# A change to a kernel

A Trainium2 kernel in raw Bass. Each change is traced through the code before it is run; then its result is given, and at the end why.

## The inputs

From the reference program:

~~~python
D_MODEL = 1024
BATCH = 1
SEQ = 512
DEPTH = 2
DEC_BATCH = 8
DEC_SEQ = 8
PAST_LEN = 256
PAGE_SIZE = 128
N_META = 16
N_EVEN = (DEPTH + 1) // 2
N_ODD = DEPTH // 2
A_HEAD_DIM = 64
A_HEADS = (D_MODEL // 2) // A_HEAD_DIM
A_KV_HEADS = 2
IDX_HEADS = 4
IDX_DIM = 64
TOPK_MAX = 256
META_BONUS = 1e30
Q_BLOCK = 128
ROPE_THETA = 500000.0
ROPE_FRAC = 4
DN_DK = 128
DN_DV = 128
DN_HEADS = (D_MODEL // 2) // DN_DV
CONV_W = 4
HG_DK = 128
HG_HEADS = D_MODEL // HG_DK
HG_DV = D_MODEL // HG_HEADS
CHUNK = 64
D_FF = 4 * D_MODEL
A_Q_W = A_HEADS * A_HEAD_DIM
A_KV_W = A_KV_HEADS * A_HEAD_DIM
IDX_Q_W = IDX_HEADS * IDX_DIM
DN_QK_W = DN_HEADS * DN_DK
DN_V_W = DN_HEADS * DN_DV
CONV_DIM = 2 * DN_QK_W + DN_V_W
EVEN_SPLITS = (A_Q_W, A_KV_W, A_KV_W, IDX_Q_W, IDX_DIM, IDX_HEADS, CONV_DIM, DN_HEADS, DN_HEADS, DN_V_W)
EVEN_IN = A_Q_W + 2 * A_KV_W + IDX_Q_W + IDX_DIM + IDX_HEADS + CONV_DIM + 2 * DN_HEADS + DN_V_W
EVEN_OUT = A_Q_W + DN_V_W
HG_F = HG_HEADS * HG_DK
~~~

The reference program's inputs, by name, type and shape:

~~~text
x_prompt: float32 [1, 512, 1024]
x_sample: float32 [8, 8, 1024]
cache_k: float32 [1, 20, 128, 2, 64]
cache_v: float32 [1, 20, 128, 2, 64]
cache_ik: float32 [1, 20, 128, 64]
state_conv: float32 [1, 8, 3, 1536]
state_delta: float32 [1, 8, 4, 128, 128]
state_hgrn: float32 [1, 8, 8, 128, 128]
page_table: int32 [8, 2]
meta: float32 [16, 1024]
ln_mix: float32 [2, 1024]
ln_ffn: float32 [2, 1024]
ln_final: float32 [1024]
w_in_e: float32 [1, 1024, 3148]
w_out_e: float32 [1, 1024, 1024]
dn_conv: float32 [1, 4, 1536]
dn_a_log: float32 [1, 4]
dn_dt_bias: float32 [1, 4]
dn_norm: float32 [1, 128]
w_in_o: float32 [1, 1024, 4096]
w_out_o: float32 [1, 1024, 1024]
hg_lb: float32 [2, 1024]
hg_norm: float32 [1, 128]
w_up: float32 [2, 1024, 4096]
w_down: float32 [2, 4096, 1024]
~~~

## The kernel

This version passes the check below. Parts that the changes do not touch are left out, as marked.

~~~python
from contextlib import ExitStack
import numpy as np
import concourse.bass as bass
from concourse import mybir
F32 = mybir.dt.float32
F32R = mybir.dt.float32r
I32 = mybir.dt.int32
ALU = mybir.AluOpType
ACT = mybir.ActivationFunctionType
AX = mybir.AxisListType
P = 128
D = 1024
KT = D // P
NS, QS = 8, 8
SAMP = NS * QS
META = 16
HEAD = SAMP + META
SEQ = 512
T = HEAD + SEQ
HALF = T // 2
NT = 1 + SEQ // P
PAST, PAGE = 256, 128
NPG = PAST // PAGE
NPOOL = 20
GROUP = 8
SLOTS = 4
A_HEADS, KVH, HD = 8, 2, 64
IDX_HEADS = 4
DNH = 4
HGH = 8
CONV_W = 4
NSEG = NS + 1
# ... lines 33 to 36 left out
U_EVEN, U_OUT_E, U_FFN, U_ODD, U_OUT_O = 24, 8, 64, 32, 8
VUNITS = 8
UNITS = U_EVEN + U_OUT_E + U_FFN + U_ODD + U_OUT_O + U_FFN
# ... lines 40 to 42 left out
ROWS = [HEAD] + [P] * (NT - 1)
COL0 = [0] + [HEAD + P * i for i in range(NT - 1)]
LEVELS = 7
HLEVELS = 6
HC = 64
# ... lines 48 to 62 left out
    cos, sin = np.ones((P, T)), np.zeros((P, T))
# ... lines 64 to 68 left out
    seg = np.full(P, -1)
    seg[:SAMP] = np.arange(SAMP) // QS
    seg[SAMP:HEAD] = NS
    same = (seg[:, None] == seg[None, :]) & (seg[:, None] >= 0)
# ... lines 73 to 104 left out
    at, cols = {}, 0
    for n, v in parts.items():
        at[n] = (cols, v.shape[1])
        cols += v.shape[1]
    return np.concatenate([v.astype(np.float32) for v in parts.values()], axis=1), at, keep.astype(np.float32)
def hybrid_step(nc, x, consts, keep, at, w, wsmall, vecs, stconv, sdelta, shgrn, kpages, ikpages, vpages, ptab,
                y, krows, vrows, ikrows, convo_p, convo_s, delta_p, delta_s, hgrn_p, hgrn_s):
    ctx = ExitStack()
    with ctx:
        def sb(name, shape, dt=F32):
            return ctx.enter_context(nc.sbuf_tensor(name, shape, dt))
        def sem(name):
            return ctx.enter_context(nc.semaphore(name))
        ps = ctx.enter_context(nc.psum_tensor("ps", [P, 8, 512], F32))
# ... lines 119 to 123 left out
        x_lo, hid, _, wsp, x_hi = overlay(("x_lo", [P, KT, T], F32R), ("hid", [P, 2, GROUP, T], F32R),
                                          ("gap", [P, NARENA - NX - NSPLIT - 2 * GROUP * T], F32),
                                          ("wsp", [P, 2, 2, KT * P], F32R), ("x_hi", [P, KT, T], F32R))
# ... lines 127 to 131 left out
        vec = sb("vec", [P, vecs.shape[1]])
        sq = sb("sq", [P, 2, T])
        rn = sb("rn", [P, T])
# ... lines 135 to 138 left out
        def C(name):
            a, n = at[name]
            return cst[:, a:a + n]
        def region(a, *dims):
            n = int(np.prod(dims))
            assert a + n <= NARENA, (a, dims)
            v = arena[:, a:a + n]
            if len(dims) == 1:
                return v
            if len(dims) == 2:
                return v.rearrange("p (a b) -> p a b", a=dims[0])
            return v.rearrange("p (a b c) -> p a b c", a=dims[0], b=dims[1])
        V_LN = 0
        V_CONV = 40
        V_DN, V_HGN = 88, 89
# ... lines 154 to 156 left out
        lbv = sb("lbv", [P, 2, 8])
        proj = region(0, 24, T)
# ... lines 159 to 163 left out
        S = {}
        def sg(name):
            if name not in S:
                S[name] = sem(name)
            return S[name]
# ... lines 169 to 175 left out
            def link(ins, name=None):
                s_ = sg(name) if name else chain
                counts[s_.name] = counts.get(s_.name, 0) + 1
                ins.then_inc(s_, 1)
                eng.wait_ge(s_, counts[s_.name])
            return link
        dlink = linker(nc.vector, dve_chain)
        alink = linker(nc.scalar, act_chain)
# ... lines 184 to 214 left out
        def act_root(dst, sums, scale, bias, logs, roots):
            nc.scalar.activation(pairs(dst), sums, ACT.Ln, scale=scale, bias=bias).then_inc(sg(logs), 1)
            counts[logs] = counts.get(logs, 0) + 1
            nc.scalar.wait_ge(sg(logs), counts[logs])
            nc.scalar.activation(dst, dst, ACT.Exp, scale=-0.5).then_inc(sg(roots), 1)
# ... lines 220 to 225 left out
                    mm = nc.tensor.matmul(ps[:, 6 + e, 0:HALF], C("ones"), sq[:, k % 2, e * HALF:(e + 1) * HALF],
                                          start=(k == 0), stop=(k == KT - 1))
# ... lines 228 to 238 left out
        def act_x_hi(src, k, ready, n):
            nc.scalar.wait_ge(sg(ready), n)
            nc.scalar.activation(x_hi[:, k, :], src[:, k, :], ACT.Copy).then_inc(sg("x_hi"), 1)
        split_count = [0]
        def dve_x_lo(src, k):
            split_count[0] += 1
            nc.vector.wait_ge(sg("x_hi"), split_count[0])
            nc.vector.tensor_tensor(x_lo[:, k, :], src[:, k, :], x_hi[:, k, :].bitcast(F32), ALU.subtract)\
                .then_inc(sg("x_split"), 1)
# ... lines 248 to 258 left out
        def pe_unit(base, per, i, j, x, first=None):
# ... lines 260 to 286 left out
        def act_dense(groups, u0, dst, func, more=True):
# ... lines 288 to 296 left out
        def dve_w_los(groups, u0, more=True):
# ... lines 298 to 329 left out
        def act_ffn(n, u0, more=True):
# ... lines 331 to 338 left out
        def dve_ffn(n, u0, more=True):
# ... lines 340 to 373 left out
        G_BETA, G_G, G_IW, G_A, G_B, G_C, G_ED = range(7)
# ... lines 375 to 479 left out
                    mm = nc.tensor.matmul(ps[:, 2 * (n % 2) + e, 0:HALF], C("ones"),
                                          sq[:, n % 2, e * HALF:(e + 1) * HALF], start=True, stop=True)
# ... lines 482 to 487 left out
        xflat = xn.rearrange("p k t -> p (k t)")
# ... lines 489 to 494 left out
        X = [region(512 * t, 4, P) for t in range(NT)]
# ... lines 496 to 506 left out
        def bank(b, R=P, C_=P):
# ... lines 508 to 541 left out
                    mm = nc.tensor.transpose(bank(0, R)[:, hd], kT(hd, t), C("ident"))
# ... lines 543 to 668 left out
        sp_st = sb("sp_st", [P, 2, 4, P])
# ... lines 670 to 683 left out
                mm = nc.tensor.transpose(bank(1, HEAD)[:, hd], rT[:, hd, 0:HEAD], C("ident"))
# ... lines 685 to 690 left out
                        nc.tensor.matmul(bank(1, R)[:, hd], ct[:, 8 + hd, COL0[t]:COL0[t] + R], C("ident"),
                                         start=True, stop=False)
# ... lines 693 to 737 left out
        def act_gdn_scan():
            for t in range(NT):
# ... lines 740 to 747 left out
                for hd in range(DNH):
                    ins = nc.scalar.activation(vnew[0:R, hd, :], bank(2, R)[:, hd], ACT.Copy,
                                               scale=G(G_BETA)[0:R, t, hd:hd + 1])
                ins.then_inc(sg("sc_vn"), 1)
        def dve_gdn_scan(link):
# ... lines 753 to 755 left out
            for t in range(NT):
# ... lines 757 to 772 left out
                for hd in range(DNH):
                    ins = nc.vector.scalar_tensor_tensor(out=sp_st[:, (t + 1) % 2, hd, :], in0=sp_st[:, t % 2, hd, :],
# ... lines 775 to 779 left out
        def gate_norm(eng, nh, o, z, nv, tag, base_bank):
            if eng == "act":
                for n in range(nh):
                    if n == 0:
                        nc.scalar.wait_ge(*o["ready"])
                    if n >= 2:
                        nc.scalar.wait_ge(sg(tag + "_mm"), n - 1)
                    nc.scalar.activation(sq[:, n % 2, :], o["v"](n), ACT.Square).then_inc(sg(tag + "_sq"), 1)
                    nc.scalar.wait_ge(sg(tag + "_mm"), n + 1)
                    if n:
                        nc.scalar.wait_ge(sg(tag + "_x"), n)
                    act_root(rn[:, :], ps[:, base_bank:base_bank + 2, 0:HALF], 1.0 / P, C("eps"), tag + "_ln",
                             tag + "_rt")
                    if n:
                        act_x_hi(xn, KT - nh + n - 1, tag + "_out", n)
                act_x_hi(xn, KT - 1, tag + "_out", nh)
                return
            if eng == "pe":
                for n in range(nh):
                    nc.tensor.wait_ge(sg(tag + "_sq"), n + 1)
                    if n:
                        nc.tensor.wait_ge(sg(tag + "_ln"), n)
                    for e in range(2):
                        mm = nc.tensor.matmul(ps[:, base_bank + e, 0:HALF], C("ones"),
                                              sq[:, n % 2, e * HALF:(e + 1) * HALF], start=True, stop=True)
                    mm.then_inc(sg(tag + "_mm"), 1)
                return
            for n in range(nh):
                nc.vector.wait_ge(sg(tag + "_rt"), n + 1)
                dlink(nc.vector.scalar_tensor_tensor(out=o["v"](n), in0=o["v"](n), scalar=vec[:, nv:nv + 1],
                                                     in1=rn[:, :], op0=ALU.mult, op1=ALU.mult), tag + "_x")
                nc.vector.tensor_tensor(xn[:, KT - nh + n, :], o["v"](n), z(n), ALU.mult).then_inc(sg(tag + "_out"), 1)
                if n:
# ... lines 813 to 823 stand in the diff
        sc, wk, gt, eq, cum = [region(2608 + 512 * n, 512) for n in range(5)]
        rel = [region(2608 + 2560 + 512 * n, 512) for n in range(2)]
# ... lines 826 to 828 left out
        best = sb("best", [P, 8])
        cnt = sb("cnt", [P, 2])
        SEL = [(t, ROWS[t], P * t) for t in range(1, NT)] + [(0, SAMP, PAST + SAMP)]
        def pool_sample_queries():
# ... lines 833 to 837 left out
            for s in range(NS):
                c = slice(QS * s, QS * (s + 1))
                ins = nc.gpsimd.tensor_copy(iqpad[:, :, s, c], proj[:, IQ0:IQ0 + 2, c])
# ... lines 841 to 909 left out
                link(nc.vector.tensor_tensor_scan(c_, C("one")[v].to_broadcast([R, W - a]), e_, 0.0,
                                                  ALU.mult, ALU.add))
# ... lines 912 to 941 left out
        on = region(2608 + 2 * T + 1280, 512)
# ... lines 943 to 957 left out
        def pe_logits(n):
            it = ITEMS[n]
            W = width(it)
# ... lines 961 to 999 left out
                mm = nc.tensor.transpose(ps[0:K, tb, tc:tc + P], lm[n % 2][:, c:c + K], C("ident"))
# ... lines 1001 to 1040 left out
                    mm = nc.tensor.transpose(ps[:, 7, P * u:P * (u + 1)], on[:, P * u:P * (u + 1)], C("ident"))
            else:
                mm = nc.tensor.transpose(ps[0:HD, 7, 0:P], on[:, 0:HD], C("ident"))
# ... lines 1044 to 1059 left out
        def dve_attention(link):
            for n in range(len(ITEMS) + 2):
                if n < len(ITEMS):
                    it = ITEMS[n]
                    W = width(it)
# ... lines 1065 to 1073 left out
                if 1 <= n <= len(ITEMS):
# ... lines 1075 to 1081 left out
                    if it[0] == "p" and it[1] == 4:
                        ins = nc.vector.tensor_copy(pT[m % 2][:, 4, :], ps[:, 5, P:2 * P])
# ... lines 1084 to 1101 left out
        def act_attention():
            for n in range(len(ITEMS) + 2):
# ... lines 1104 to 1127 left out
                if n - 2 in DONE:
# ... lines 1129 to 1135 left out
                    for e in range(2):
                        if it[0] == "s":
                            g, a = it[1:]
                            src = ps[0:HD, 7, 0:P].rearrange("p (s h q) -> p h s q", s=4, h=4)[:, e::2]
                            dst = xn[HD * e:HD * (e + 1), 2 * g:2 * g + 2, 32 * a:32 * (a + 1)]\
                                .rearrange("p h (s q) -> p h s q", s=4)
                        else:
                            src = ps[0:HD, 7, 0:P].rearrange("p (h q) -> p h q", h=8)[:, e::2]
                            dst = xn[HD * e:HD * (e + 1), 0:4, SAMP:HEAD]
# ... lines 1145 to 1160 stand in the diff
        def pe_values5():
            for j in range(VUNITS):
                a, q = j // 4, j % 4
                nc.tensor.wait_ge(w_lo, Units.values + j + 1)
                nc.tensor.wait_ge(bank_free, Units.values + 2)
                wh, wl = wsp[:, j % 2, 0, :], wsp[:, j % 2, 1, :]
                for t in range(NT):
                    if a and q == 0 and v_bank(a, t) < NT:
                        nc.tensor.wait_ge(sg("v_out"), v_bank(a, t) + 1)
# ... lines 1170 to 1177 left out
        def act_values5():
            for j in range(VUNITS):
# ... lines 1180 to 1182 left out
                if q == 3:
                    nc.scalar.wait_ge(w_used, Units.values + j + 1)
                    for t in range(NT):
                        nc.scalar.activation(v5[0:ROWS[t], t, 512 * a:512 * (a + 1)], ps[0:ROWS[t], v_bank(a, t), :],
                                             ACT.Copy).then_inc(sg("v_out"), 1)
# ... lines 1188 to 1191 left out
        def blocks(v, l):
            b = 1 << l
            return v[:, FROM[l]:T].rearrange("p (n o b) -> p n o b", o=2, b=b)
        NL = HLEVELS + 1
        def ends(v):
            out = []
            for a, n, c in ((0, NS, QS), (SAMP, 1, META), (HEAD, SEQ // HC, HC)):
# ... lines 1199 to 1431 stand in the diff
                    sp.wait_ge(w_lo, SLOTS * i + (SLOTS * a + s + 1))
                    sp.dma_start(ring[:, s, :], w[SLOTS * i + (SLOTS * (a + 1) + s)]).then_inc(w_in[s], 16)
        block = ctx.enter_context(nc.Block())
        @block.sync
        def _(sp):
            sp.dma_start(h[:, :, :], x).then_inc(x_in, 16)
            for s in range(SLOTS):
                sp.dma_start(ring[:, s, :], w[s]).then_inc(w_in[s], 16)
            sp_weights(sp, 0, U_EVEN // SLOTS)
            sp.wait_ge(sg("pt_in"), 16)
            sp.wait_ge(w_used, U_EVEN)
            for s in range(NS):
                for g in range(NPG):
                    pg = sp.value_load(pt_sb[0:1, NPG * s + g:NPG * s + g + 1], min_val=0, max_val=NPOOL - 1)
                    c = slice(PAGE * g, PAGE * (g + 1))
                    sp.dma_start(kp[:, s, c], kpages[pg]).then_inc(sg("pages_in"), 16)
# ... lines 1448 to 1454 stand in the diff
            sp.wait_ge(sg("hs_out0"), 16 * (HGH // 2))
            sp.wait_ge(sg("hs_out1"), 16 * (HGH // 2))
            sp.wait_ge(sg("hp_out"), 16)
        @block.gpsimd
        def _(pool):
            pool.dma_start(pt_sb[:, :], ptab).then_inc(sg("pt_in"), 16)
            pool.wait_ge(w_used, U_EVEN)
# ... lines 1462 to 1480 left out
            pool.wait_ge(sg("sc_s"), NT)
            pool.dma_start(delta_s, st).then_inc(sg("state_out"), 16)
# ... lines 1483 to 1489 stand in the diff
            act.dma_start(vec[:, :], vecs).then_inc(const_in, 16)
            act.dma_start(wsm, wsmall).then_inc(small_in, 16)
# ... lines 1492 to 1511 left out
            gate_norm("act", DNH, O_E, z_e, V_DN, "ge", 6)
            act_out(Units.out_e)
            act_norm(1)
            act_ffn(0, Units.ffn0)
            act_norm(2)
            act.wait_ge(sg("state_out"), 32)
# ... lines 1518 to 1530 stand in the diff
            act_norm(4)
        @block.vector
        def _(dve):
            dve.wait_ge(const_in, 32)
            dlink(nc.vector.memset(mx[:, :], 0.0), "bank_free")
            dlink(nc.vector.memset(mx[:, :], 0.0), "bank_free")
# ... lines 1537 to 1557 left out
            dve_ffn(0, Units.ffn0)
            dve_norm(2, xn)
            dve_w_los(3, Units.odd)
            for j in range(VUNITS - 2):
                dve_w_lo(Units.values, VUNITS, 0, j + 2)
# ... lines 1563 to 1575 stand in the diff
            dve_norm(4, xn)
        @block.tensor
        def _(pe):
# ... lines 1579 to 1591 left out
            pe_dense(1, Units.out_e, 1)
            pe_norm(1)
            pe_ffn(0, Units.ffn0)
            pe_norm(2)
            pe_dense(3, Units.odd, 3)
# ... lines 1597 to 1604 stand in the diff
            pe_norm(4)
def unit_columns():
# ... lines 1607 to 1622 left out
def kernel(x_prompt, x_sample, cache_k, cache_v, cache_ik, state_conv, state_delta, state_hgrn, page_table,
# ... lines 1624 to 1627 left out
    A = np.asarray
# ... lines 1629 to 1632 left out
    table, at, keep = constant_table()
# ... lines 1634 to 1641 left out
    lb = A(hg_lb)
# ... lines 1643 to 1647 left out
        cols(lb[0]), cols(lb[1])], axis=1)
    ins = {
# ... lines 1650 to 1672 left out
    for name, shape in outs.items():
        args[name] = nc.dram_tensor("out_" + name, shape, F32, kind="ExternalOutput").ap()
    hybrid_step(nc, at=at, **args)
# ... lines 1676 to 1693 left out
~~~

## The check

Each version is built for the chip and then run in the instruction-level simulator with its race detector on. The run must end, and the outputs must be finite and agree with the reference within bounds. A version can fail by a data race, a semaphore race, a deadlock, NaN or inf, wrong values, a read of memory that it has not written, or a refusal by the build. The simulator fills memory that was never written with NaN and refuses most reads of bytes that still belong to an earlier tile.

## Change 1, to the kernel above

~~~diff
--- before.py
+++ after.py
@@ -813,11 +813,8 @@
                     dve_x_lo(xn, KT - nh + n - 1)
             dve_x_lo(xn, KT - 1)
         O_E = {"ready": (sg("sc_ob"), NT), "v": lambda n: oT[:, n, :]}
-        O_O = {"ready": (sg("hp_ob"), SEQ // HC), "v": lambda n: region(0, HGH, T)[:, n, :]}
         def z_e(n):
             return proj[:, Z0 + n, :]
-        def z_o(n):
-            return proj[:, 16 + n, :]
         bias = [None] + [region(o, HEAD + P * i) for i, o in ((1, 0), (2, 208), (3, 544), (4, 1008))]
         sbias = region(1600, PAST + HEAD)
         ebias = region(1936, 2, PAST + HEAD)
@@ -1145,16 +1142,21 @@
                         ins = nc.scalar.activation(dst, src, ACT.Copy)
                     ins.then_inc(sg("mix_a"), 1)
         v5 = region(24 * T, NT, HGH * P)
-        kd5 = region(24 * T + 5120, NT, HGH * P)
-        at5 = region(24 * T + 10240, HGH, NT, P)
-        hmask = region(24 * T + 15360, NSEG, P)
+        HB = 24 * T + NT * HGH * P
+        at5 = [region(HB + NT * P * e, NT, P) for e in range(2)]
+        kd5 = region(HB + 2 * NT * P, NT, P)
+        hsp = region(HB + 3 * NT * P, SEQ // HC, P)
+        HC0 = HB + 3 * NT * P + SEQ // HC * P
+        hmask = region(HC0, NSEG, P)
+        kkall = region(HC0 + NSEG * P, HGH, T)
+        hst = [region(HC0 + NSEG * P + HGH * T + NS * P * e, NS, P) for e in range(2)]
+        qe = region(HC0 + NSEG * P + HGH * T + 2 * NS * P, T)
         xt = [xn[:, k, :] for k in range(KT)]
-        cb, lg, kk, dd, ee, kdT = xt[0], xt[1], xt[2], xt[3], (xt[4], xt[5]), xt[6]
+        cb, dd, ee, kdT = (xt[0], xt[1]), (xt[2], xt[3]), (xt[4], xt[5]), (xt[6], xt[7])
         xe = [sq[:, 0, :], sq[:, 1, :]]
-        hst = [xflat[:, 4 * T + 1024 * e:4 * T + 1024 * (e + 1)].rearrange("p (s c) -> p s c", s=NS) for e in range(2)]
-        hp_st = [xflat[:, 1024 * e:1024 * (e + 1)].rearrange("p (h c) -> p h c", h=HGH) for e in range(2)]
+        hp_fin = sp_st.rearrange("p a h c -> p (a h) c")
         oT5 = region(0, HGH, T)
-        ecl = sb("ecl", [P, HGH, NSEG + SEQ // HC])
+        ecl = sb("ecl", [P, 2, NSEG + SEQ // HC])
         FROM = [0, 0, 0, SAMP, HEAD, HEAD]
         def v_bank(a, t):
             return (NT * a + t) % 8
@@ -1199,233 +1201,299 @@
                 w_ = v[:, a:a + n * c].rearrange("p (n c) -> p n c", c=c)
                 out.append((w_, w_[:, :, c - 1:c]))
             return out
+        PERIODS = range(HGH + 2)
+        def dec_no(hd, l):
+            return NL * hd + 1 + l
         def act_hgrn():
             nc.scalar.wait_ge(sg("lb_diff"), 1)
-            alink(nc.scalar.activation(lbv[:, :, :], lbv[:, :, :], ACT.Sigmoid), "lb")
+            nc.scalar.wait_ge(sg("v_out"), 2 * NT)
+            nc.scalar.activation(lbv[:, :, :], lbv[:, :, :], ACT.Sigmoid).then_inc(sg("lb"), 1)
             for hd in range(HGH):
+                nc.scalar.activation(kkall[:, hd], proj[:, hd, :], ACT.Sigmoid, scale=-1.0)\
+                    .then_inc(sg("hg_sig"), 1)
+                nc.scalar.activation(proj[:, hd, :], proj[:, hd, :], ACT.Sigmoid).then_inc(sg("hg_sig"), 1)
+            nc.scalar.preload_act_table_set("natural_log_exp_and_others")
+            act_front_ln(0)
+            act_decay(dec_no(0, -1), 0)
+            for hd in PERIODS:
+                for l in range(NL):
+                    if hd < HGH and l < HLEVELS:
+                        act_decay(dec_no(hd, l), FROM[l])
+                    if 0 <= hd - 1 < HGH:
+                        act_hgrn_post(hd - 1, l)
+                    if l == 1 and 0 <= hd - 2:
+                        nc.scalar.wait_ge(sg("go_mm"), hd - 1)
+                        act_root(rn[:, :], ps[:, 6:8, 0:HALF], 1.0 / P, C("eps"), "go_ln", "go_rt")
+                    if l == 3 and hd + 1 < HGH:
+                        act_front_ln(hd + 1)
+                    if l == 5:
+                        if hd + 1 < HGH:
+                            act_decay(dec_no(hd + 1, -1), 0)
+                        if hd < HGH:
+                            if hd:
+                                nc.scalar.wait_ge(sg("hg_done"), hd)
+                            nc.scalar.activation(qe, cb[hd % 2], ACT.Exp).then_inc(sg("hg_qe"), 1)
+        def act_front_ln(hd):
+            nc.scalar.wait_ge(sg("hg_f"), hd + 1)
+            nc.scalar.activation(proj[:, hd, :], proj[:, hd, :], ACT.Ln).then_inc(sg("hg_ln"), 1)
+        def act_decay(i, a):
+            nc.scalar.wait_ge(sg("hg_dif"), i + 1)
+            if i >= 2:
+                nc.scalar.wait_ge(sg("hg_mul"), i - 1)
+            nc.scalar.activation(ee[i % 2][:, a:T], dd[i % 2][:, a:T], ACT.Exp).then_inc(sg("hg_exp"), 1)
+        def act_hgrn_post(hd, l):
+            if l == 0:
+                nc.scalar.wait_ge(sg("hg_kt"), hd + 1)
                 if hd:
-                    nc.scalar.wait_ge(sg("hg_done"), hd)
-                    nc.scalar.wait_ge(sg("hg_kdt"), hd)
-                nc.scalar.activation(kk, proj[:, hd, :], ACT.Sigmoid, scale=-1.0).then_inc(sg("hg_sig"), 1)
-                nc.scalar.activation(lg, proj[:, hd, :], ACT.Sigmoid).then_inc(sg("hg_sig"), 1)
-                nc.scalar.wait_ge(sg("hg_f"), hd + 1)
-                nc.scalar.activation(lg, lg, ACT.Ln).then_inc(sg("hg_ln"), 1)
-                for e in range(HLEVELS + 2):
-                    n = (HLEVELS + 2) * hd + e
-                    if e == 1:
-                        nc.scalar.wait_ge(sg("hg_cb"), hd + 1)
-                        nc.scalar.activation(lg, cb, ACT.Exp).then_inc(sg("hg_ecb"), 1)
-                        continue
-                    i = (HLEVELS + 1) * hd + (0 if e == 0 else e - 1)
-                    nc.scalar.wait_ge(sg("hg_dif"), i + 1)
-                    if i >= 2:
-                        nc.scalar.wait_ge(sg("hg_mul"), i - 1)
-                    a = 0 if e == 0 else FROM[e - 2]
-                    nc.scalar.activation(ee[i % 2][:, a:T], dd[:, a:T], ACT.Exp).then_inc(sg("hg_exp"), 1)
-                nc.scalar.wait_ge(sg("hg_kt"), hd + 1)
-                nc.scalar.activation(kd5[:, 1:NT, P * hd:P * (hd + 1)],
-                                     ps[:, 4, :].rearrange("p (t c) -> p t c", t=4), ACT.Copy)
-                nc.scalar.activation(kd5[0:HEAD, 0, P * hd:P * (hd + 1)], ps[0:HEAD, 5, 0:P], ACT.Copy)\
-                    .then_inc(sg("hg_kdt"), 1)
+                    nc.scalar.wait_ge(sg("hp_kv"), hd)
+                nc.scalar.activation(kd5[:, 1:NT, :], ps[:, 4, :].rearrange("p (t c) -> p t c", t=4), ACT.Copy)
+                nc.scalar.activation(kd5[0:HEAD, 0, :], ps[0:HEAD, 5, 0:P], ACT.Copy).then_inc(sg("hg_kdt"), 1)
+            if l == 2:
+                nc.scalar.wait_ge(sg("hs_o"), hd + 1)
+                nc.scalar.activation(oT5[:, hd, 0:HEAD], ps[:, 5, 0:HEAD], ACT.Copy).then_inc(sg("hs_ob"), 1)
+            if l == 6:
+                nc.scalar.wait_ge(sg("hp_o"), hd + 1)
+                nc.scalar.activation(oT5[:, hd, HEAD:T], ps[:, 4, :], ACT.Copy).then_inc(sg("hp_ob"), 1)
+                nc.scalar.wait_ge(sg("hp_ob"), hd + 1)
+                if hd:
+                    nc.scalar.wait_ge(sg("go_x"), hd)
+                nc.scalar.activation(rn[:, :], oT5[:, hd, :], ACT.Square).then_inc(sg("go_sq"), 1)
         def pool_hgrn():
-            nc.gpsimd.memset(at5, 0.0).then_inc(sg("hg_zero"), 1)
+            for e in range(2):
+                nc.gpsimd.memset(at5[e], 0.0).then_inc(sg("hg_zero"), 1)
+            pool_dif_end(0)
             for hd in range(HGH):
-                nc.gpsimd.wait_ge(sg("hg_cb"), hd + 1)
-                i = (HLEVELS + 1) * hd
-                if i:
-                    nc.gpsimd.wait_ge(sg("hg_exp"), i)
-                for (w_, l_), (o_, _) in zip(ends(cb), ends(dd)):
-                    ins = nc.gpsimd.tensor_tensor(o_, l_.to_broadcast(list(w_.shape)), w_, ALU.subtract)
-                ins.then_inc(sg("hg_dif"), 1)
                 for l in range(HLEVELS):
-                    nc.gpsimd.wait_ge(sg("hg_exp"), i + l + 1)
+                    i = dec_no(hd, l)
+                    nc.gpsimd.wait_ge(sg("hg_exp"), i - 1)
                     b = 1 << l
-                    c_, d_ = blocks(cb, l), blocks(dd, l)
+                    c_, d_ = blocks(cb[hd % 2], l), blocks(dd[i % 2], l)
                     mid = c_[:, :, 0, b - 1:b].to_broadcast([P, c_.shape[1], b])
                     nc.gpsimd.tensor_tensor(d_[:, :, 0, :], mid, c_[:, :, 0, :], ALU.subtract)
                     nc.gpsimd.tensor_tensor(d_[:, :, 1, :], c_[:, :, 1, :], mid, ALU.subtract)\
                         .then_inc(sg("hg_dif"), 1)
+                    if l == 3:
+                        if hd:
+                            nc.gpsimd.wait_ge(sg("hs_kv"), hd)
+                        nc.gpsimd.tensor_tensor(hmask[0:HEAD], v5[0:HEAD, 0:1, P * hd:P * (hd + 1)]
+                                                .to_broadcast([HEAD, NSEG, P]),
+                                                C("seg")[0:HEAD, :].rearrange("p (s o) -> p s o", o=1)
+                                                .to_broadcast([HEAD, NSEG, P]), ALU.mult).then_inc(sg("hs_vm"), 1)
+                if hd + 1 < HGH:
+                    pool_dif_end(hd + 1)
+        def pool_dif_end(hd):
+            i = dec_no(hd, -1)
+            nc.gpsimd.wait_ge(sg("hg_cb"), hd + 1)
+            if i >= 2:
+                nc.gpsimd.wait_ge(sg("hg_exp"), i - 1)
+            for (w_, l_), (o_, _) in zip(ends(cb[hd % 2]), ends(dd[i % 2])):
+                ins = nc.gpsimd.tensor_tensor(o_, l_.to_broadcast(list(w_.shape)), w_, ALU.subtract)
+            ins.then_inc(sg("hg_dif"), 1)
+        def dve_front_f(hd):
+            nc.vector.wait_ge(sg("hg_sig"), 2 * hd + 2)
+            nc.vector.tensor_scalar(kkall[:, hd], kkall[:, hd], lbv[:, 1, hd:hd + 1], None, ALU.mult)
+            nc.vector.tensor_scalar(proj[:, hd, :], proj[:, hd, :], lbv[:, 1, hd:hd + 1], lbv[:, 0, hd:hd + 1],
+                                    ALU.mult, ALU.add).then_inc(sg("hg_f"), 1)
+        def dve_front_scan(hd):
+            nc.vector.wait_ge(sg("hg_ln"), hd + 1)
+            if hd >= 2:
+                nc.vector.wait_ge(sg("hg_qe"), hd - 1)
+                nc.vector.wait_ge(sg("hg_dif"), NL * (hd - 1))
+            nc.vector.tensor_tensor_scan(cb[hd % 2], C("sin"), proj[:, hd, :], 0.0, ALU.mult, ALU.add)\
+                .then_inc(sg("hg_cb"), 1)
+        def dve_front_kd(hd):
+            i = dec_no(hd, -1)
+            nc.vector.wait_ge(sg("hg_exp"), i + 1)
+            nc.vector.wait_ge(sg("hg_f"), hd + 1)
+            if hd >= 2:
+                nc.vector.wait_ge(sg("hg_kt"), hd - 1)
+            nc.vector.tensor_tensor(kdT[hd % 2], kkall[:, hd], ee[i % 2], ALU.mult).then_inc(sg("hg_mul"), 1)
+        def dve_level(hd, l):
+            n, i = NL * hd + l, dec_no(hd, l)
+            nc.vector.wait_ge(sg("hg_exp"), i + 1)
+            if n >= 2:
+                nc.vector.wait_ge(sg("hg_g"), xe_reader(hd, l))
+            e_, x_ = blocks(ee[i % 2], l), blocks(xe[l % 2], l)
+            nc.vector.tensor_tensor(x_[:, :, 0, :], blocks(kkall[:, hd], l)[:, :, 0, :], e_[:, :, 0, :], ALU.mult)
+            nc.vector.tensor_tensor(x_[:, :, 1, :], blocks(proj[:, 8 + hd, :], l)[:, :, 1, :], e_[:, :, 1, :],
+                                    ALU.mult).then_inc(sg("hg_mul"), 1)
         def dve_hgrn(link):
-            nc.vector.wait_ge(sg("hg_zero"), 1)
+            nc.vector.wait_ge(sg("hg_zero"), 2)
             nc.vector.wait_ge(sg("lb"), 1)
             nc.vector.wait_ge(sg("keep_in"), 16)
-            for hd in range(HGH):
-                i = (HLEVELS + 1) * hd
-                q = proj[:, 8 + hd, :]
-                nc.vector.wait_ge(sg("hg_sig"), 2 * hd + 2)
-                nc.vector.tensor_scalar(kk, kk, lbv[:, 1, hd:hd + 1], None, ALU.mult)
-                link(nc.vector.tensor_scalar(lg, lg, lbv[:, 1, hd:hd + 1], lbv[:, 0, hd:hd + 1], ALU.mult, ALU.add),
-                     "hg_f")
-                nc.vector.wait_ge(sg("hg_ln"), hd + 1)
-                if hd:
-                    nc.vector.wait_ge(sg("hg_dif"), i)
-                link(nc.vector.tensor_tensor_scan(cb, C("sin"), lg, 0.0, ALU.mult, ALU.add), "hg_cb")
-                nc.vector.wait_ge(sg("hg_exp"), i + 1)
-                if hd:
-                    nc.vector.wait_ge(sg("hg_kt"), hd)
-                nc.vector.tensor_tensor(kdT, kk, ee[i % 2], ALU.mult).then_inc(sg("hg_mul"), 1)
-                for l in range(HLEVELS):
-                    n = NL * hd + l
-                    nc.vector.wait_ge(sg("hg_exp"), i + l + 2)
-                    if n >= 2:
-                        nc.vector.wait_ge(sg("hg_g"), xe_reader(hd, l))
-                    e_, x_ = blocks(ee[(i + l + 1) % 2], l), blocks(xe[l % 2], l)
-                    nc.vector.tensor_tensor(x_[:, :, 0, :], blocks(kk, l)[:, :, 0, :], e_[:, :, 0, :], ALU.mult)
-                    nc.vector.tensor_tensor(x_[:, :, 1, :], blocks(q, l)[:, :, 1, :], e_[:, :, 1, :], ALU.mult)\
-                        .then_inc(sg("hg_mul"), 1)
-                    if l:
+            nc.vector.wait_ge(sg("state_out"), 32)
+            dve_front_f(0)
+            dve_front_scan(0)
+            dve_front_kd(0)
+            for hd in PERIODS:
+                for l in range(NL):
+                    if hd < HGH and l < HLEVELS:
+                        dve_level(hd, l)
+                    p_, g_ = hd - 1, hd - 2
+                    post = 0 <= p_ < HGH
+                    if l == 3 and post:
+                        nc.vector.wait_ge(sg("hs_m"), p_ + 1)
+                        if hd < HGH:
+                            nc.vector.wait_ge(sg("hg_g"), NL * hd + 3)
+                        link(nc.vector.tensor_copy(hsp[:, 0, :], ps[:, meta_bank(p_), P:2 * P]), "hs_m0")
+                    if l == 0 and post:
+                        take(p_, HLEVELS)
+                        nc.vector.wait_ge(sg("hg_qe"), p_ + 1)
+                        q = proj[:, 8 + p_, :]
+                        nc.vector.tensor_tensor(q, q, qe, ALU.mult)
+                        a = 0
+                        for _, l_ in ends(qe):
+                            n = l_.shape[1]
+                            ins = nc.vector.tensor_copy(ecl[:, p_ % 2, a:a + n].rearrange("p (n o) -> p n o", o=1), l_)
+                            a += n
+                        link(ins, "hg_done")
+                    if l and hd < HGH:
                         take(hd, l - 1)
-                take(hd, HLEVELS - 1)
-                take(hd, HLEVELS)
-                nc.vector.wait_ge(sg("hg_ecb"), hd + 1)
-                link(nc.vector.tensor_tensor(q, q, lg, ALU.mult))
-                a = 0
-                for _, l_ in ends(lg):
-                    n = l_.shape[1]
-                    ins = nc.vector.tensor_copy(ecl[:, hd, a:a + n].rearrange("p (n o) -> p n o", o=1), l_)
-                    a += n
-                link(ins, "hg_done")
+                    if l == 1 and hd + 1 < HGH:
+                        dve_front_f(hd + 1)
+                    if l == 2 and 0 <= g_:
+                        o = oT5[:, g_, :]
+                        nc.vector.wait_ge(sg("go_rt"), g_ + 1)
+                        link(nc.vector.scalar_tensor_tensor(out=o, in0=o, scalar=vec[:, V_HGN:V_HGN + 1],
+                                                            in1=rn[:, :], op0=ALU.mult, op1=ALU.mult), "go_x")
+                        nc.vector.tensor_tensor(o, o, proj[:, 16 + g_, :], ALU.mult).then_inc(sg("go_out"), 1)
+                    if l == 3 and post:
+                        nc.vector.wait_ge(sg("hs_kv"), p_ + 1)
+                        for s in range(NS):
+                            st_ = hst[p_ % 2][:, s, :]
+                            ins = nc.vector.scalar_tensor_tensor(out=st_, in0=st_, scalar=ecl[:, p_ % 2, s:s + 1],
+                                                                 in1=ps[:, 6 + s // 4, P * (s % 4):P * (s % 4 + 1)],
+                                                                 op0=ALU.mult, op1=ALU.add)
+                        ins.then_inc(sg("hs_s"), 1)
+                    if l == 4 and hd + 1 < HGH:
+                        dve_front_scan(hd + 1)
+                    if l == 5 and post:
+                        nc.vector.wait_ge(sg("hp_kv"), p_ + 1)
+                        for c in range(SEQ // HC):
+                            dst = hsp[:, c + 1, :] if c + 1 < SEQ // HC else hp_fin[:, p_, :]
+                            link(nc.vector.scalar_tensor_tensor(
+                                out=dst, in0=hsp[:, c, :], scalar=ecl[:, p_ % 2, NSEG + c:NSEG + c + 1],
+                                in1=ps[:, 6 + c // 4, P * (c % 4):P * (c % 4 + 1)], op0=ALU.mult, op1=ALU.add), "hp_s")
+                    if l == 6 and hd + 1 < HGH:
+                        dve_front_kd(hd + 1)
         def xe_reader(hd, l):
             return NL * hd + l - 1 if l >= 2 else NL * (hd - 1) + HLEVELS - 1 + (l % 2)
         def take(hd, l):
             n = NL * hd + l
             m = C("ident" if l == HLEVELS else f"lev{l}").bitcast(I32)
             nc.vector.wait_ge(sg("hg_g"), n + 1)
+            if hd >= 2 and l == 0:
+                nc.vector.wait_ge(sg("hp_o"), hd - 1)
             b = 2 * (n % 2)
-            nc.vector.copy_predicated(at5[:, hd, 1:NT, :], m.rearrange("p (o c) -> p o c", o=1).to_broadcast([P, 4, P]),
-                                      ps[:, b, :].rearrange("p (t c) -> p t c", t=4))
+            a_ = at5[hd % 2]
+            ins = nc.vector.copy_predicated(a_[:, 1:NT, :], m.rearrange("p (o c) -> p o c", o=1)
+                                            .to_broadcast([P, 4, P]),
+                                            ps[:, b, :].rearrange("p (t c) -> p t c", t=4))
             r = slice(0, HEAD) if l < 3 or l == HLEVELS else slice(SAMP, HEAD)
             if l <= 3 or l == HLEVELS:
-                ins = nc.vector.copy_predicated(at5[r, hd, 0, r], m[r, r], ps[r, b + 1, r])
-                dlink(ins, "hg_take")
+                ins = nc.vector.copy_predicated(a_[r, 0, r], m[r, r], ps[r, b + 1, r])
+            dlink(ins, "hg_take")
+        def meta_bank(hd):
+            return 2 * ((NL * (hd + 1) + 2) % 2) + 1
+        def pe_level(hd, l):
+            n = NL * hd + l
+            if n >= 2:
+                nc.tensor.wait_ge(sg("hg_take"), n - 1)
+            if l == HLEVELS:
+                nc.tensor.wait_ge(sg("hg_f"), hd + 1)
             else:
-                dlink(nc.vector.memset(cnt[:, 0:1], 0.0), "hg_take")
+                nc.tensor.wait_ge(sg("hg_mul"), dec_no(hd, l) + 1)
+            b = 2 * (n % 2)
+            x_ = xe[l % 2]
+            for t in range(NT):
+                c = slice(COL0[t], COL0[t] + ROWS[t])
+                o = ps[0:HEAD, b + 1, 0:HEAD] if t == 0 else ps[:, b, P * (t - 1):P * t]
+                if l == HLEVELS:
+                    mm = nc.tensor.matmul(o, kkall[:, hd, c], proj[:, 8 + hd, c], start=True, stop=True)
+                elif t or l < 3:
+                    mm = nc.tensor.matmul(o, x_[:, c], x_[:, c], start=True, stop=True)
+                elif l == 3:
+                    c = slice(SAMP, HEAD)
+                    mm = nc.tensor.matmul(ps[c, b + 1, c], x_[:, c], x_[:, c], start=True, stop=True)
+            mm.then_inc(sg("hg_g"), 1)
         def pe_hgrn():
-            for hd in range(HGH):
+            for hd in PERIODS:
                 for l in range(NL):
-                    n = NL * hd + l
-                    i = (HLEVELS + 1) * hd
-                    if n >= 2:
-                        nc.tensor.wait_ge(sg("hg_take"), n - 1)
-                    nc.tensor.wait_ge(sg("hg_mul"), i + min(l + 2, HLEVELS + 1))
-                    b = 2 * (n % 2)
-                    x_ = xe[l % 2]
-                    for t in range(NT):
-                        c = slice(COL0[t], COL0[t] + ROWS[t])
-                        o = ps[0:HEAD, b + 1, 0:HEAD] if t == 0 else ps[:, b, P * (t - 1):P * t]
-                        if l == HLEVELS:
-                            mm = nc.tensor.matmul(o, kk[:, c], proj[:, 8 + hd, c], start=True, stop=True)
-                        elif t or l < 3:
-                            mm = nc.tensor.matmul(o, x_[:, c], x_[:, c], start=True, stop=True)
-                        elif l == 3:
-                            c = slice(SAMP, HEAD)
-                            mm = nc.tensor.matmul(ps[c, b + 1, c], x_[:, c], x_[:, c], start=True, stop=True)
-                    mm.then_inc(sg("hg_g"), 1)
-                    if l == 0:
-                        if hd:
-                            nc.tensor.wait_ge(sg("hg_kdt"), hd)
-                        for t in range(NT):
-                            c = slice(COL0[t], COL0[t] + ROWS[t])
-                            o = ps[0:HEAD, 5, 0:P] if t == 0 else ps[:, 4, P * (t - 1):P * t]
-                            mm = nc.tensor.transpose(o, kdT[:, c], C("ident"))
-                        mm.then_inc(sg("hg_kt"), 1)
-        def pe_hgrn_scan():
-            nc.tensor.wait_ge(sg("hg_done"), HGH)
-            nc.tensor.wait_ge(sg("hg_kdt"), HGH)
-            for hd in range(HGH):
+                    p_ = hd - 1
+                    post = 0 <= p_ < HGH
+                    if l == 2 and post:
+                        nc.tensor.wait_ge(sg("hg_kdt"), p_ + 1)
+                        nc.tensor.wait_ge(sg("hs_vm"), p_ + 1)
+                        nc.tensor.wait_ge(sg("hg_take"), min(NL * hd + 1, NL * HGH))
+                        nc.tensor.matmul(ps[:, meta_bank(p_), P:2 * P], kd5[0:HEAD, 0, :], hmask[0:HEAD, NS, :],
+                                         start=True, stop=True).then_inc(sg("hs_m"), 1)
+                    if hd < HGH:
+                        pe_level(hd, l)
+                    if l == 0 and 0 <= hd - 2:
+                        nc.tensor.wait_ge(sg("go_sq"), hd - 1)
+                        for e in range(2):
+                            mm = nc.tensor.matmul(ps[:, 6 + e, 0:HALF], C("ones"), rn[:, e * HALF:(e + 1) * HALF],
+                                                  start=True, stop=True)
+                        mm.then_inc(sg("go_mm"), 1)
+                    if post:
+                        pe_hgrn_post(p_, l)
+        def pe_hgrn_post(hd, l):
+            vh = slice(P * hd, P * (hd + 1))
+            if l == 0:
+                if hd:
+                    nc.tensor.wait_ge(sg("hp_ob"), hd)
+                    nc.tensor.wait_ge(sg("hs_ob"), hd)
+                for t in range(NT):
+                    c = slice(COL0[t], COL0[t] + ROWS[t])
+                    o = ps[0:HEAD, 5, 0:P] if t == 0 else ps[:, 4, P * (t - 1):P * t]
+                    mm = nc.tensor.transpose(o, kdT[hd % 2][:, c], C("ident"))
+                mm.then_inc(sg("hg_kt"), 1)
+            if l == 1:
+                nc.tensor.wait_ge(sg("hg_kdt"), hd + 1)
+                nc.tensor.wait_ge(sg("hg_done"), hd + 1)
                 nc.tensor.wait_ge(sg("hs_in" + str(hd % 2)), 16 * (hd // 2 + 1))
-                if hd:
-                    nc.tensor.wait_ge(sg("hs_ob"), hd)
-                o = ps[:, 0, 0:HEAD]
                 for s in range(NS):
                     c = slice(QS * s, QS * (s + 1))
-                    nc.tensor.matmul(ps[:, 0, c], hst[hd % 2][:, s, :], proj[:, 8 + hd, c], start=(s == 0),
+                    nc.tensor.matmul(ps[:, 5, c], hst[hd % 2][:, s, :], proj[:, 8 + hd, c], start=(s == 0),
                                      stop=False, skip_group_check=True)
-                mm = nc.tensor.matmul(o, v5[0:HEAD, 0, P * hd:P * (hd + 1)], at5[0:HEAD, hd, 0, 0:HEAD],
-                                      start=False, stop=True, skip_group_check=True)
-                mm.then_inc(sg("hs_o"), 1)
-                nc.tensor.wait_ge(sg("hs_vm"), hd + 1)
+                nc.tensor.matmul(ps[:, 5, 0:HEAD], v5[0:HEAD, 0, vh], at5[hd % 2][0:HEAD, 0, 0:HEAD],
+                                 start=False, stop=True, skip_group_check=True).then_inc(sg("hs_o"), 1)
+            if l == 2:
                 if hd:
-                    nc.tensor.wait_ge(sg("hs_s"), hd)
-                for b, (a, n) in enumerate(((0, 4), (4, 4), (8, 1))):
-                    mm = nc.tensor.matmul(ps[:, 1 + b, 0:n * P], kd5[0:HEAD, 0, P * hd:P * (hd + 1)],
-                                          hmask[0:HEAD, a:a + n, :].rearrange("p s c -> p (s c)"),
+                    nc.tensor.wait_ge(sg("go_ln"), hd)
+                for b in range(2):
+                    mm = nc.tensor.matmul(ps[:, 6 + b, :], kd5[0:HEAD, 0, :],
+                                          hmask[0:HEAD, 4 * b:4 * b + 4, :].rearrange("p s c -> p (s c)"),
                                           start=True, stop=True)
                 mm.then_inc(sg("hs_kv"), 1)
-            nc.tensor.wait_ge(sg("hs_ob"), HGH)
-            nc.tensor.wait_ge(sg("hs_s"), HGH)
-            for c in range(SEQ // HC):
-                t, r = 1 + c // 2, slice(HC * (c % 2), HC * (c % 2) + HC)
-                c0 = HEAD + HC * c
-                kv = 2 + 2 * (c % 2)
-                if c >= 2:
-                    nc.tensor.wait_ge(sg("hp_s"), c - 1)
-                for hd in range(HGH):
-                    mm = nc.tensor.matmul(ps[:, kv + hd // 4, P * (hd % 4):P * (hd % 4 + 1)],
-                                          kd5[r, t, P * hd:P * (hd + 1)], v5[r, t, P * hd:P * (hd + 1)],
+            if l == 4:
+                nc.tensor.wait_ge(sg("hs_s"), hd + 1)
+                for c in range(SEQ // HC):
+                    t, r = 1 + c // 2, slice(HC * (c % 2), HC * (c % 2) + HC)
+                    mm = nc.tensor.matmul(ps[:, 6 + c // 4, P * (c % 4):P * (c % 4 + 1)], kd5[r, t, :], v5[r, t, vh],
                                           start=True, stop=True)
                 mm.then_inc(sg("hp_kv"), 1)
-                if c:
-                    nc.tensor.wait_ge(sg("hp_s"), c)
-                if c >= 2:
-                    nc.tensor.wait_ge(sg("hp_ob"), c - 1)
-                for hd in range(HGH):
-                    o = ps[:, c % 2, HC * hd:HC * (hd + 1)]
-                    nc.tensor.matmul(o, v5[r, t, P * hd:P * (hd + 1)], at5[r, hd, t, r], start=True, stop=False)
-                    mm = nc.tensor.matmul(o, hp_st[c % 2][:, hd, :], proj[:, 8 + hd, c0:c0 + HC],
+            if l == 6:
+                nc.tensor.wait_ge(sg("hp_s"), SEQ // HC * (hd + 1) - 1)
+                for c in range(SEQ // HC):
+                    t, r = 1 + c // 2, slice(HC * (c % 2), HC * (c % 2) + HC)
+                    o = ps[:, 4, HC * c:HC * (c + 1)]
+                    nc.tensor.matmul(o, v5[r, t, vh], at5[hd % 2][r, t, r], start=True, stop=False)
+                    mm = nc.tensor.matmul(o, hsp[:, c, :], proj[:, 8 + hd, HEAD + HC * c:HEAD + HC * (c + 1)],
                                           start=False, stop=True)
                 mm.then_inc(sg("hp_o"), 1)
-        def pool_hgrn_scan():
-            for hd in range(HGH):
-                if hd == 0:
-                    nc.gpsimd.wait_ge(sg("hg_done"), HGH)
-                    nc.gpsimd.wait_ge(sg("hg_kt"), HGH)
+        def sp_hgrn_states(sp):
+            sp.wait_ge(sg("v_out"), 2 * NT)
+            for hd in range(HGH + 2):
                 if hd >= 2:
-                    nc.gpsimd.wait_ge(sg("hs_out" + str(hd % 2)), 16 * (hd // 2))
-                nc.gpsimd.dma_start(hst[hd % 2], shgrn[:, hd]).then_inc(sg("hs_in" + str(hd % 2)), 16)
-                if hd:
-                    nc.gpsimd.wait_ge(sg("hs_kv"), hd)
-                nc.gpsimd.tensor_tensor(hmask[0:HEAD], v5[0:HEAD, 0:1, P * hd:P * (hd + 1)]
-                                        .to_broadcast([HEAD, NSEG, P]),
-                                        C("seg")[0:HEAD, :].rearrange("p (s o) -> p s o", o=1)
-                                        .to_broadcast([HEAD, NSEG, P]), ALU.mult).then_inc(sg("hs_vm"), 1)
-                if hd:
-                    pool_state_out(hd - 1)
-            pool_state_out(HGH - 1)
-            nc.gpsimd.wait_ge(sg("hp_s"), SEQ // HC)
-            nc.gpsimd.dma_start(hgrn_p, hp_st[0]).then_inc(sg("hp_out"), 16)
-        def pool_state_out(hd):
-            nc.gpsimd.wait_ge(sg("hs_s"), hd + 1)
-            nc.gpsimd.dma_start(hgrn_s[:, hd], hst[hd % 2]).then_inc(sg("hs_out" + str(hd % 2)), 16)
-        def dve_hgrn_scan(link):
-            for hd in range(HGH):
-                nc.vector.wait_ge(sg("hs_kv"), hd + 1)
-                for s in range(NS):
-                    nc.vector.scalar_tensor_tensor(out=hst[hd % 2][:, s, :], in0=hst[hd % 2][:, s, :],
-                                                   scalar=ecl[:, hd, s:s + 1],
-                                                   in1=ps[:, 1 + s // 4, P * (s % 4):P * (s % 4 + 1)],
-                                                   op0=ALU.mult, op1=ALU.add)
-                link(nc.vector.tensor_copy(hp_st[0][:, hd, :], ps[:, 3, 0:P]), "hs_s")
-            for c in range(SEQ // HC):
-                nc.vector.wait_ge(sg("hp_kv"), c + 1)
-                if c:
-                    nc.vector.wait_ge(sg("hp_o"), c)
-                kv = 2 + 2 * (c % 2)
-                for hd in range(HGH):
-                    ins = nc.vector.scalar_tensor_tensor(out=hp_st[(c + 1) % 2][:, hd, :], in0=hp_st[c % 2][:, hd, :],
-                                                         scalar=ecl[:, hd, NSEG + c:NSEG + c + 1],
-                                                         in1=ps[:, kv + hd // 4, P * (hd % 4):P * (hd % 4 + 1)],
-                                                         op0=ALU.mult, op1=ALU.add)
-                link(ins, "hp_s")
-        def act_hgrn_scan():
-            for hd in range(HGH):
-                nc.scalar.wait_ge(sg("hs_o"), hd + 1)
-                nc.scalar.activation(oT5[:, hd, 0:HEAD], ps[:, 0, 0:HEAD], ACT.Copy).then_inc(sg("hs_ob"), 1)
-            for c in range(SEQ // HC):
-                nc.scalar.wait_ge(sg("hp_o"), c + 1)
-                nc.scalar.activation(oT5[:, :, HEAD + HC * c:HEAD + HC * (c + 1)],
-                                     ps[:, c % 2, :].rearrange("p (h c) -> p h c", h=HGH), ACT.Copy)\
-                    .then_inc(sg("hp_ob"), 1)
+                    sp.wait_ge(sg("hs_s"), hd - 1)
+                    sp.dma_start(hgrn_s[:, hd - 2], hst[hd % 2]).then_inc(sg("hs_out" + str(hd % 2)), 16)
+                if hd < HGH:
+                    if hd >= 2:
+                        sp.wait_ge(sg("hs_out" + str(hd % 2)), 16 * (hd // 2))
+                    sp.dma_start(hst[hd % 2], shgrn[:, hd]).then_inc(sg("hs_in" + str(hd % 2)), 16)
+            sp.wait_ge(sg("hp_s"), SEQ // HC * HGH)
+            sp.dma_start(hgrn_p, hp_fin).then_inc(sg("hp_out"), 16)
         def sp_weights(sp, a, b):
             with sp.Fori(0, b - a) as i:
                 for s in range(SLOTS):
@@ -1448,7 +1516,9 @@
                     for b in (0, HD):
                         sp.dma_start(ikp[b:b + HD, s, c], ikpages[pg]).then_inc(sg("pages_in"), 16)
                     sp.dma_start(vp[:, NPG * s + g, :], vpages[pg]).then_inc(sg("pages_in"), 16)
-            sp_weights(sp, U_EVEN // SLOTS, UNITS // SLOTS - 1)
+            sp_weights(sp, U_EVEN // SLOTS, Units.out_o // SLOTS)
+            sp_hgrn_states(sp)
+            sp_weights(sp, Units.out_o // SLOTS, UNITS // SLOTS - 1)
             sp.wait_ge(sg("x_f"), 5 * KT)
             sp.dma_start(y, xn[:, :, :]).then_inc(sg("y_out"), 16)
             sp.wait_ge(sg("y_out"), 16)
@@ -1483,7 +1553,6 @@
             pool.dma_start(delta_p, sp_st[:, NT % 2]).then_inc(sg("state_out"), 16)
             pool.wait_ge(sg("v_out"), 2 * NT)
             pool_hgrn()
-            pool_hgrn_scan()
         @block.scalar
         def _(act):
             act.dma_start(cst[:, :], consts).then_inc(const_in, 16)
@@ -1518,13 +1587,14 @@
             act_dense(1, Units.odd, proj, ACT.Copy)
             act_dense(2, Units.odd + 8, region(8 * T, 16, T), ACT.Silu)
             act_values5()
-            act.wait_ge(sg("v_out"), 2 * NT)
             act_hgrn()
-            act_hgrn_scan()
-            act.wait_ge(sg("hp_ob"), SEQ // HC)
+            act.wait_ge(sg("go_mm"), HGH)
             act_w_hi(Units.out_o, GROUP, 0, 0)
             act_w_hi(Units.out_o, GROUP, 0, 1)
-            gate_norm("act", HGH, O_O, z_o, V_HGN, "go", 6)
+            act.wait_ge(sg("hs_out0"), 16 * (HGH // 2))
+            act.wait_ge(sg("hs_out1"), 16 * (HGH // 2))
+            for k in range(KT):
+                act_x_hi(oT5, k, "go_out", k + 1)
             act_out(Units.out_o)
             act_norm(3)
             act_ffn(1, Units.ffn1, more=False)
@@ -1563,13 +1633,10 @@
             lower_bounds()
             dve.wait_ge(sg("v_out"), 2 * NT)
             dve_hgrn(dlink)
-            dve_hgrn_scan(dlink)
-            dve.wait_ge(sg("hs_out0"), 16 * (HGH // 2))
-            dve.wait_ge(sg("hs_out1"), 16 * (HGH // 2))
-            dve.wait_ge(sg("hp_out"), 16)
             dve_w_lo(Units.out_o, GROUP, 0, 0)
             dve_w_lo(Units.out_o, GROUP, 0, 1)
-            gate_norm("dve", HGH, O_O, z_o, V_HGN, "go", 6)
+            for k in range(KT):
+                dve_x_lo(oT5, k)
             dve_out(Units.out_o)
             dve_norm(3, xn)
             dve_ffn(1, Units.ffn1, more=False)
@@ -1597,8 +1664,6 @@
             pe_values5()
             pe.wait_ge(sg("v_out"), 2 * NT)
             pe_hgrn()
-            pe_hgrn_scan()
-            gate_norm("pe", HGH, O_O, z_o, V_HGN, "go", 6)
             pe_dense(1, Units.out_o, 4)
             pe_norm(3)
             pe_ffn(1, Units.ffn1)
~~~

### Trace

1. Diff order.
 - `O_O` and `z_o` are dropped.
 - Regions are re-laid: `at5` and `hst` in pairs, one-head `kd5`, and new `hsp`, `kkall`, `qe`. `cb`, `dd`, `kdT` become pairs in `xn`, `hp_fin` aliases `sp_st`, and `ecl` has two heads.
 - 5 text Banks 0-3 hold levels, 4/5 transposes and outputs, 6/7 kv and norm sums.
 - The scan functions go. SP takes the state DMAs through `sp_hgrn_states`, placed between two `sp_weights` calls.
 - Engine bodies: the gate norm calls become `act_x_hi` and `dve_x_lo` on `oT5`, and DVE loses its `hs_out` and `hp_out` waits.

2. Space. T = 592, so `HB` = 14208+5120 = 19328. `at5` ends at 20608, `kd5` at 21248, `hsp` at 22272, `hmask` at 23424, `kkall` at 28160, `hst` at 30208 and `qe` at 30800. The old end was 29568+1152 = 30720. `region` asserts against `NARENA`, whose definition is left out, so 80 more words can be neither cleared nor condemned.

3. First trip. ACT issues both sigmoids for all heads, and DVE `dve_front_f(0)` waits `hg_sig` 2. `act_front_ln(0)` waits `hg_f` 1, and the scan waits `hg_ln` 1 and gives `hg_cb` 1. Pool's `pool_dif_end(0)` has decay number 0 and gives `hg_dif` 1. ACT exp 0 gives `hg_exp` 1, and `dve_front_kd(0)` gives `hg_mul` 1. Level 0 is number 1: Pool waits `hg_exp` 0, ACT waits `hg_dif` 2, DVE waits `hg_exp` 2, PE waits `hg_mul` 2. The counts match, and no cycle appears.

4. Next head. `dec_no(1,-1)` = 7. ACT issues it at l = 5, waiting `hg_dif` 8 and `hg_mul` 6. Pool issues `hg_dif` 8 after levels 0..5 once `hg_cb` is 2, which the DVE scan gives at l = 4. That scan waits `hg_ln` 2, issued by ACT at l = 3 behind `hg_f` 2 (DVE l = 1). No circle.

5. Is `cb` overwritten under a reader? For head 2 the scan waits `hg_qe` 1 and `hg_dif` 7, which covers numbers 0..6, all of head 0. `kdT` waits `hg_kt` hd-1. `at5` is retaken after `hp_o` hd-1. These lines order the reuse.

6. Meta bank. For p = 0, n = 9 and the bank is 3, columns 128:256. PE waits `hg_take` 8, so take(1,0) has left the bank; it then runs the meta matmul and level 2. DVE waits `hs_m` 1 and `hg_g` 10 before its copy. PE next writes this bank at level 6 (n = 13), waiting take 12, which is take(1,4) at DVE l = 5, after the copy at l = 3. Ordered.

7. Banks 4/5. Transposes wait `hp_ob` and `hs_ob` hd. ACT's copies give `hg_kdt`, and the bank 5 output matmul waits that. The `oT5` copies wait `hs_o` and `hp_o`. The row `oT5[:, hd]` overwrites `proj[:, hd]`, last read by that head's scan long before. Ordered.

8. Banks 6/7. Three uses follow one another: norm sums, sample kv, prompt kv.
 - Norm to sample kv: PE at l = 2 waits `go_ln` hd.
 - Sample kv to prompt kv: `hs_s` hd+1.
 - Prompt kv to the next norm: DVE reads at l = 5 with eight increments of `hp_s`, c = 4..7 from bank 7. PE's norm matmul stands at l = 0 of the following period behind `wait_ge(sg("go_sq"), hd - 1)`.

9. Does `go_sq` cover the eighth read? ACT's Square waits `hp_ob` hd+1, which follows `hp_o`, and PE issues `hp_o` after `wait_ge(sg("hp_s"), SEQ // HC * (hd + 1) - 1)`. That is 7, 15, ..., 63: one short of each head's total. The c = 7 operation, reading `ps[:, 7, 384:512]` into `hp_fin`, is left outside this chain.

10. Does another wait close it? In a middle period, say 4, PE runs `pe_level(4, 0)` before the norm and waits `hg_take` 27, meaning through take(3,5). DVE issues that at l = 6 of period 3, after the l = 5 chain, and each link makes DVE wait on its own completion. So periods 2..7 are covered.

11. Period 8. `if hd < HGH:` skips `pe_level`. The last earlier take wait is in `pe_level(7, 6)`, n = 55, `hg_take` 54, through take(7,4). DVE issues take(7,4) at l = 5 of period 7 in `if l and hd < HGH`, which stands before the `hp_s` chain. PE then waits `hp_s` 55 and issues `hp_o` 7. At period 8, l = 0, it waits `go_sq` 7, whose chain reaches only `hp_s` 55. ACT's own `go_x` 6 wait concerns DVE l = 2 of period 7, earlier still. The matmul with e = 1 writes `ps[:, 7, 0:296]` while the 56th `hp_s` operation may still read bank 7. The wait `hg_done` 8, which would order them, comes at l = 1, after the norm matmul.

12. Period 9 is the same. `go_sq` 8 rests on `hp_s` 63, and operation 64 is at DVE period 8, l = 5. PE has no later wait on DVE: `hs_s` 8 is from l = 3. SP's wait for `hp_s` 64 feeds neither PE nor ACT's route to `go_sq`.

13. Do disjoint columns (384:512 read, 0:296 written) excuse it? The Trainium skill's PSUM page says that a TensorE write and a VectorE read in the same bank and quadrant collide even at disjoint columns. So this is a bank conflict. In simulated time the hp_o matmuls, a copy and a Square lie between, so an actual overlap is unlikely, but no semaphore orders the pair.

14. Tail. `act_w_hi(Units.out_o, ...)` waits `go_mm` 8 and writes `wsp`, near `NARENA`-8832. With an arena just over 30800 words that covers `hsp[:, 7]` (22144..22272), which the same unordered operation reads. This depends on unseen lines. `x_hi` over `hst` is guarded by the `hs_out` waits. `dve_x_lo` writes `x_lo` from `oT5` after `x_hi`; the values stay right.

15. `hp_fin` over `sp_st`: DVE waits `state_out` 32 before it, so both delta stores have landed.

16. Weighing. Values and counts look right, and no deadlock was found. The unseen `NARENA` leaves a build refusal possible. The firmest fault is the off-by-one `hp_s` wait, which leaves DVE's last bank 7 read unordered against PE's norm matmul in periods 8 and 9. A detector that follows ordering should report it; one that needs a real overlap in time or bytes would let it pass. The forecast is a data race.

Verdict before the run: it fails with a data race (chance of passing: 25 in 100).

### Result

The version failed with a data race.

~~~text
PsumBankConflict: PSUM bank conflict (core 0): PE WRITE(ps) and the earlier PE WRITE(ps) both use PSUM bank 6, partitions 0-31, and nothing orders them: the earlier instruction is PE instruction #7245 and engine PE is only synchronized with PE instructions through #7235. PSUM collision: two Tensor Engine matmuls from different row tiles (stationary operands at SBUF partitions 0 and 64, tiling mode 64x128) write the same PSUM bank quadrant (partitions 0-127 and 0-127) without ordering. The PE array runs different row tiles of one tiling mode concurrently; on trn2 this is NRT error 1004 (PSUM_COLLISION) at 4 or more fp32 columns per matmul and silently wrong sums at 1-2 columns.
Prior Instruction I-10170 :  PE Matmult wait:S[hs_s]>=1 out=[dt.float32@ps_set+3072:[[4096, 128], [1, 128]]] in=[dt.float32@arena_set+15232:[[31040, 64], [1, 128]], dt.float32@arena_set+20736:[[31040, 64], [1, 128]]] start_tensor_calc=True stop_tensor_calc=True tile_size=(64, 128) tile_position=(0, 0) 
Current Instruction I-10171 :  PE Matmult out=[dt.float32@ps_set+3200:[[4096, 128], [1, 128]]] in=[dt.float32@arena_set+2001792:[[31040, 64], [1, 128]], dt.float32@arena_set+2007296:[[31040, 64], [1, 128]]] start_tensor_calc=True stop_tensor_calc=True tile_size=(64, 128) tile_position=(64, 0) 
~~~

## Trying a fix

Both writes are prompt-kv matmuls in `pe_hgrn_post` at `l == 4`. The earlier one, at row tile 0, is c = 0; the current one, at row tile 64, is c = 1. `6 + c // 4` puts c = 0..3 in bank 6 although `r` alternates between partitions 0:64 and 64:128, so queue order alone separates the tiles. The old scan gave each parity its own banks. The repair does so too: `6 + c % 2`, in PE and DVE alike. The prompt outputs at `l == 6` mix both row tiles in bank 4, so odd chunks move to bank 5 behind `hs_ob`, and ACT's copy restores the chunk order. The short `hp_s` wait of steps 9 to 12 would leave bank 7's last read unordered, so it becomes the full count.

~~~diff
--- before.py
+++ after.py
@@ -1254,5 +1254,7 @@
             if l == 6:
                 nc.scalar.wait_ge(sg("hp_o"), hd + 1)
-                nc.scalar.activation(oT5[:, hd, HEAD:T], ps[:, 4, :], ACT.Copy).then_inc(sg("hp_ob"), 1)
+                nc.scalar.activation(oT5[:, hd, HEAD:T].rearrange("p (c e r) -> p e c r", e=2, r=HC),
+                                     ps[:, 4:6, 0:SEQ // 2].rearrange("p e (c r) -> p e c r", r=HC),
+                                     ACT.Copy).then_inc(sg("hp_ob"), 1)
                 nc.scalar.wait_ge(sg("hp_ob"), hd + 1)
                 if hd:
@@ -1374,5 +1376,5 @@
                             link(nc.vector.scalar_tensor_tensor(
                                 out=dst, in0=hsp[:, c, :], scalar=ecl[:, p_ % 2, NSEG + c:NSEG + c + 1],
-                                in1=ps[:, 6 + c // 4, P * (c % 4):P * (c % 4 + 1)], op0=ALU.mult, op1=ALU.add), "hp_s")
+                                in1=ps[:, 6 + c % 2, P * (c // 2):P * (c // 2 + 1)], op0=ALU.mult, op1=ALU.add), "hp_s")
                     if l == 6 and hd + 1 < HGH:
                         dve_front_kd(hd + 1)
@@ -1471,12 +1473,13 @@
                 for c in range(SEQ // HC):
                     t, r = 1 + c // 2, slice(HC * (c % 2), HC * (c % 2) + HC)
-                    mm = nc.tensor.matmul(ps[:, 6 + c // 4, P * (c % 4):P * (c % 4 + 1)], kd5[r, t, :], v5[r, t, vh],
+                    mm = nc.tensor.matmul(ps[:, 6 + c % 2, P * (c // 2):P * (c // 2 + 1)], kd5[r, t, :], v5[r, t, vh],
                                           start=True, stop=True)
                 mm.then_inc(sg("hp_kv"), 1)
             if l == 6:
-                nc.tensor.wait_ge(sg("hp_s"), SEQ // HC * (hd + 1) - 1)
+                nc.tensor.wait_ge(sg("hp_s"), SEQ // HC * (hd + 1))
+                nc.tensor.wait_ge(sg("hs_ob"), hd + 1)
                 for c in range(SEQ // HC):
                     t, r = 1 + c // 2, slice(HC * (c % 2), HC * (c % 2) + HC)
-                    o = ps[:, 4, HC * c:HC * (c + 1)]
+                    o = ps[:, 4 + c % 2, HC * (c // 2):HC * (c // 2 + 1)]
                     nc.tensor.matmul(o, v5[r, t, vh], at5[hd % 2][r, t, r], start=True, stop=False)
                     mm = nc.tensor.matmul(o, hsp[:, c, :], proj[:, 8 + hd, HEAD + HC * c:HEAD + HC * (c + 1)],
~~~

Each bank now takes one row tile per parity, as in the scan that passed. `hs_ob` comes from ACT at l = 2 and all eight `hp_s` from DVE at l = 5, neither needing `hp_o` of that head, so no circle forms. The full count also orders the tail write of `wsp` over `hsp`. Risks are the four-dimensional copy view, a later race in the pipeline that the first stop hid, and left-out dense code. Passing is likelier than not. Chance of passing: 70 in 100.

The patched version passed the check.

The run confirms the patch as a whole, which cures the fault; the patched version was not run on a chip. No run tested the bank 4/5 split or the longer `hp_s` wait alone. That wait gives up an overlap: the `hp_o` matmuls now wait for the eighth operation, whose `hp_fin` they never read. The norm matmul was another place for it. The `wsp` remark rests on the left-out `overlay` and `NARENA`.

## Why change 1 failed

The deciding rule is in the message and on the Trainium skill's PSUM page: two row tiles of one tiling mode may not write one bank and quadrant unordered, and queue order does not separate them. With 128 fp32 columns per matmul the page reports error 1004, so a chip is harmed too. Before the change, `kv = 2 + 2 * (c % 2)` kept the tiles in different banks, and `hp_s` guarded their reuse.

The trace in hindsight. The outcome was reached by a wrong cause: no step compared the row halves with the banks. Step 8 ordered banks 6 and 7 only between uses, not inside the l = 4 loop. Step 16, "The firmest fault is the off-by-one `hp_s` wait", is false: the firmest is the c = 0 and c = 1 pair in bank 6, first met in period 1.

The race of steps 9 to 13 does follow from the code, though no run showed it: `hp_o` rests on `hp_s` 55 and 63, against 56 and 64 needed. The patched version lacks it, since its wait before `hp_o` gives 56 and 64. That wait also precedes `go_mm` 8, closing step 14's doubt about `hsp[:, 7]`.

Steps 2 and 14 rested on unseen `NARENA`; the message's row of 31040 holds the 30800 words.

To carry over. When a loop over half-partition chunks (`r` alternating 0:64 and 64:128) is merged into one unwaited matmul burst, check that matmuls from different row tiles of one tiling mode do not write the same PSUM bank and quadrant.
